# A change to a kernel

A Trainium2 kernel in raw Bass. Each change is traced through the code before it is run; then its result is given, and at the end why.

## The inputs

From the reference program:

~~~python
D_MODEL = 1024
BATCH = 1
SEQ = 512
DEPTH = 2
HEAD_DIM = 64
ROT_DIM = HEAD_DIM // 4
ROPE_THETA = 500000.0
A_GROUPS = ((128, 1), (512, 4), (2048, 16))
A_HEADS = 8
B_HEADS = D_MODEL // (2 * HEAD_DIM)
D_FF = ((8 * D_MODEL // 3 + 255) // 256) * 256
CONV_WIDTH = 3
Q_BLOCK = 128
N_A_LAYERS = DEPTH // 2
N_B_LAYERS = DEPTH - N_A_LAYERS
NORM_EPS = 1e-6
SUBLN_EPS = 1e-5
NEG_INF = -1e30
kernel_name = "yoco_dilated_diffattn_convffn_block"
~~~

The reference program's inputs, by name, type and shape:

~~~text
x: float32 [1, 512, 1024]
c: float32 [1, 1024]
positions: int32 [1, 512]
mod_mix_w: float32 [2, 1024, 3072]
mod_mix_b: float32 [2, 3072]
mod_ffn_w: float32 [2, 1024, 3072]
mod_ffn_b: float32 [2, 3072]
norm_pre_mix: float32 [2, 1024]
norm_post_mix: float32 [2, 1024]
norm_pre_ffn: float32 [2, 1024]
norm_post_ffn: float32 [2, 1024]
ffn_w_gate: float32 [2, 1024, 2816]
ffn_w_up: float32 [2, 1024, 2816]
ffn_conv_w: float32 [2, 3, 2816]
ffn_conv_b: float32 [2, 2816]
ffn_w_down: float32 [2, 2816, 1024]
a_w_qkv: float32 [1, 1024, 4608]
a_w_o: float32 [1, 512, 1024]
kv_norm: float32 [1024]
kv_mod_w: float32 [1024, 2048]
kv_mod_b: float32 [2048]
b_w_k: float32 [1024, 1024]
b_w_v: float32 [1024, 1024]
b_w_q: float32 [1, 1024, 1024]
b_lambda_q1: float32 [1, 64]
b_lambda_k1: float32 [1, 64]
b_lambda_q2: float32 [1, 64]
b_lambda_k2: float32 [1, 64]
b_subln: float32 [1, 128]
b_w_o: float32 [1, 1024, 1024]
~~~

## The kernel

This version passes the check below. Parts that the changes do not touch are left out, as marked.

~~~python
import math
from contextlib import ExitStack
import numpy as np
import concourse.bass as bass
from concourse import mybir
F32 = mybir.dt.float32
F32R = mybir.dt.float32r
BF16 = mybir.dt.bfloat16
I32 = mybir.dt.int32
ALU = mybir.AluOpType
ACT = mybir.ActivationFunctionType
AX = mybir.AxisListType
P = 128
HEAD_DIM = 64
# ... lines 15 to 19 left out
SCORE_SCALE = HEAD_DIM ** -0.5
LAYER_B = 1
LAM_INIT = 0.8 - 0.6 * math.exp(-0.3 * LAYER_B)
CLASSES = 4
# ... lines 24 to 27 left out
        self.stream, self.k, self.step, self.before = stream, k, step, before
class Count:
    def __init__(self, eng):
        self.eng, self.n, self.turn, self.per = eng, {}, None, {}
# ... lines 32 to 36 left out
        per = self.per.get(sig.stream, 0)
        assert per % sig.k == 0 and value > 0, (sig.stream, per, event)
        return sig.sems[event % sig.k], (self.turn * (per // sig.k * sig.step) + value if per else value)
    def done(self, sig, ahead=0):
        return self._number(sig, ahead, 1)
    def here(self, sig, ahead=0):
        event = self.n.get(sig.stream, 0) + ahead
        return sig.sems[event % sig.k], sig.step
    def at(self, stream, k):
        assert self.turn is None or self.per.get(stream, 0) % k == 0, (stream, k)
        return self.n.get(stream, 0) % k
    def passed(self, stream, events=1):
        self.n[stream] = self.n.get(stream, 0) + events
    def loop(self, turns, **per):
        return _Loop(self, turns, per)
class _Loop:
    def __init__(self, count, turns, per):
        self.count, self.turns, self.per = count, turns, per
# ... lines 55 to 58 left out
        c.turn, c.per = self.fori.__enter__(), self.per
# ... lines 60 to 69 left out
        c.turn, c.per = None, {}
        return False
def yoco_trunk(nc, x, c, positions, mod_mix_w, mod_mix_b, mod_ffn_w, mod_ffn_b,
# ... lines 73 to 76 left out
    _, T, D = x.shape
    FF = ffn_w_gate.shape[2]
    DT = D // P
    FT = FF // P
    NT = T // P
    A_INNER = a_w_o.shape[1]
    PAIRS = A_INNER // P
# ... lines 84 to 90 left out
    MIX, FFN, KV = (0, 3 * DT), (6 * DT, 9 * DT), 12 * DT
    NMOD = 14 * DT
    C_ROW, PRE_MIX, POST_MIX, PRE_FFN, POST_FFN, KVN = 0, DT, 3 * DT, 5 * DT, 7 * DT, 9 * DT
    NVEC = 10 * DT
    CONV = 4 * FT
    with ExitStack() as ctx:
        def sb(name, shape, dt=F32, where=ctx):
            return where.enter_context(nc.sbuf_tensor(name, shape, dt))
# ... lines 99 to 103 left out
        macc = sb("macc", [P, DT, P])
        identf = sb("identf", [P, P])
        onesf = sb("onesf", [P, P])
        identb = sb("identb", [P, P], BF16)
        band = sb("band", [P, 7 * P], BF16)
        near = sb("near", [P, 2 * P], BF16)
        causal = sb("causal", [P, T], BF16)
        cosT = sb("cosT", [P, T])
        sinT = sb("sinT", [P, T])
# ... lines 113 to 123 left out
        tmp = sb("tmp", [P, 4, T])
        gb = sb("gb", [P, D])
        nmax = sb("nmax", [P, 2, 2])
        den = sb("den", [P, 4, 2])
        rden = sb("rden", [P, NT, 2])
# ... lines 129 to 132 left out
        Y_SUM, Y_RMS, X_SUM, X_RMS = (stat[:, j * NT:(j + 1) * NT] for j in range(4))
        ffn_mem, l0_mem, l1_mem = ExitStack(), ExitStack(), ExitStack()
        with ffn_mem:
            hhi = sb("hhi", [P, DT, T], F32R, ffn_mem)
            hlo = sb("hlo", [P, DT, T], F32R, ffn_mem)
            ghi = sb("ghi", [P, FT, T], F32R, ffn_mem)
# ... lines 139 to 145 stand in the diff
            prob = sb("prob", [P, 2, 6 * P], F32, l0_mem)
            probT = sb("probT", [P, 2, 6 * P], F32, l0_mem)
# ... lines 148 to 153 stand in the diff
            xn0 = sb("xn0", [P, NT, D], F32, start_mem)
            rows = sb("rows", [P, 4, P], F32, start_mem)
            row1 = sb("row1", [1, 5, P], F32, start_mem)
# ... lines 157 to 159 left out
            ang = sb("ang", [P, 3, T], F32, start_mem)
# ... lines 161 to 170 left out
            qkB1 = sb("qkB1", [P, 2, T], F32, l1_mem)
# ... lines 172 to 191 left out
            return ctx.enter_context(nc.psum_tensor(name, shape, F32))
        ps = pb("ps", [P, 8, T])
        accs, scores, turned, pv_acc = ps[:, 0:3, :], ps[:, 3:5, :], [ps[:, 5, :], ps[:, 6, :]], ps[:, 7, :]
# ... lines 195 to 200 stand in the diff
            return Signal(nc, ctx, name, stream, k, step, before)
        w_landed = signal("w_landed", "chunk", 3, 16)
        hi_ready = signal("hi_ready", "chunk")
        lo_ready = signal("lo_ready", "chunk")
        chunk_used = signal("chunk_used", "chunk")
        acc_free = signal("acc_free", "bank", 3)
        t_ready = signal("t_ready", "tjob")
# ... lines 208 to 214 stand in the diff
        pv_ready = signal("pv_ready", "unit")
        o_out = signal("o_out", "unit", before=1)
        o_square = signal("o_square", "unit1")
        o_var = signal("o_var", "unit1")
# ... lines 219 to 224 stand in the diff
        y_done = signal("y_done", "ydone")
        y_summed = signal("y_summed", "tok")
        y_rms = signal("y_rms", "tok")
# ... lines 228 to 238 left out
        h_ready = signal("h_ready", "h")
# ... lines 240 to 244 left out
        s_chain = signal("s_chain", "schain")
# ... lines 246 to 251 left out
        masks_ready = signal("masks_ready", "masks_ready")
# ... lines 253 to 262 left out
        sines_ready = signal("sines_ready", "sines_ready")
# ... lines 264 to 266 left out
        x_scaled = signal("x_scaled", "x_scaled")
        m_known = signal("m_known", "m_known")
# ... lines 269 to 275 stand in the diff
            return slice(j * P, (j + 1) * P)
        def by_class(ap):
            return ap.rearrange("p (i c) -> p c i", c=CLASSES)
        def classed(ap):
            return ap.rearrange("p (c i) -> p c i", c=CLASSES)
        def score_mask0(cls):
            return band[:, (3 - cls) * P:(3 - cls) * P + T]
        block = ctx.enter_context(nc.Block())
        @block.sync
        def _(sp):
            at = Count(sp)
            def load(src, cols=P):
                sp.wait_ge(*at.done(lo_ready, -3))
                k = src.shape[1]
                dst = raw[:, at.at("chunk", 3), 0:k * cols].rearrange("p (k n) -> p k n", n=cols)
# ... lines 291 to 300 left out
            for dst, src in ((PRE_MIX, norm_pre_mix), (POST_MIX, norm_post_mix), (PRE_FFN, norm_pre_ffn), (POST_FFN, norm_post_ffn)):
                sp.dma_start(rows[dst:dst + 2 * DT, 0, :], src.rearrange("l (r n) -> (l r) n", n=P)).then_inc(*at.here(vec_landed))
            sp.dma_start(rows[KVN:KVN + DT, 0, :], kv_norm.rearrange("(r n) -> r n", n=P)).then_inc(*at.here(vec_landed))
            sp.dma_start(x_tok[:], x[0].rearrange("(t p) d -> p t d", p=P)).then_inc(*at.here(x_landed))
            for j in range(DT):
                sp.dma_start(mstart[:, j], columns(mod_mix_w[0], 2 * P * j, 2 * P)).then_inc(mods_landed[j].sems[0], 16)
            def load_pair(start):
# ... lines 308 to 315 stand in the diff
                    load(columns(ffn_w_gate[layer], ft * P))
                    load(columns(ffn_w_up[layer], ft * P))
                for ft in range(FT):
# ... lines 319 to 338 left out
        def _(pe):
            at = Count(pe)
            def product(out_, w, rhs_hi, rhs_lo, first, last):
                slot, cols = w
                pe.matmul(out_, whi[:, slot, cols], rhs_hi, start=first, stop=False)
                pe.matmul(out_, whi[:, slot, cols], rhs_lo, start=False, stop=False)
                return pe.matmul(out_, wlo[:, slot, cols], rhs_hi, start=False, stop=last)
            def project(rhs, k0, k1, ksteps=DT, first=True, last=True, stride=P, col0=0, done=True, open_=True):
                bank = acc[at.at("bank", 3)]
                slot = at.at("chunk", 3)
                if open_:
                    if first:
                        pe.wait_ge(*at.done(acc_free, -3))
                    pe.wait_ge(*at.done(lo_ready))
                for k in range(k0, k1):
                    mm = product(bank[:], (slot, slice(k * stride + col0, k * stride + col0 + P)), rhs[0](k), rhs[1](k),
                                 first and k == 0, last and k == ksteps - 1)
                if done:
                    mm.then_inc(*at.here(chunk_used))
                    at.passed("chunk")
                    if last:
                        at.passed("bank")
            def keep_warm(n, bank=None):
                for _ in range(n):
                    pe.matmul((pv_acc if bank is None else bank), identb[:], causal[:], start=True, stop=True)
# ... lines 364 to 381 left out
            def tiles(hi, lo, base=0):
                return (lambda k: hi[:, base + k, :]), (lambda k: lo[:, base + k, :])
# ... lines 384 to 389 left out
            def turn_tiles(srcs):
                bank = job()
                for j, s in enumerate(srcs):
                    ins = pe.transpose(bank[:, tile_cols(j)], s, identf[:])
                job_done(ins)
            def mod_columns(n0, n):
                pe.wait_ge(*at.done(m_summed, -1))
                columns_of([macc[:, n0 + j, :] for j in range(n)])
# ... lines 398 to 524 left out
            for j0, j1 in ((0, 3), (3, 5)):
                pe.wait_ge(*at.done(m0_summed, j1 - 1))
                bank = job()
                for j in range(j0, j1):
                    for half in range(2):
                        ins = pe.matmul(bank[:, 2 * (j - j0) + half:2 * (j - j0) + half + 1], macc0[:, 2 * DVE_MODS[j] + half, :],
                                        onesf[:, 0:1], start=True, stop=True)
                job_done(ins)
# ... lines 533 to 603 stand in the diff
                enter((h, h, h), (0, 0, 0))
                for n in range(2 * FT):
                    if n > 2:
                        project(h, 0, DT)
                    ft = n // 2
# ... lines 609 to 683 left out
        def _(act):
            at = Count(act)
            def split_head(ahead=2):
                slot = (at.n.get("chunk", 0) + ahead) % 3
                act.wait_ge(*at.done(w_landed, ahead))
                act.wait_ge(*at.done(chunk_used, ahead - 3))
                act.activation(whi[:, slot, :], raw[:, slot, :], ACT.Copy).then_inc(*at.here(hi_ready, ahead))
            def job_ready():
                act.wait_ge(*at.done(t_ready))
                return turned[at.at("tjob", 2)]
            def job_read(ins):
                ins.then_inc(*at.here(t_free))
                at.passed("tjob")
# ... lines 697 to 787 left out
            for t in range(NT):
                act.activation(junk(0), x_tok[:, t, :], ACT.Square, scale=D ** -0.5,
                               accum_out=X_SUM[:, t:t + 1]).then_inc(*at.here(x_squared))
# ... lines 791 to 793 left out
            for t in range(NT):
                act.activation(xn0[:, t, :], x_tok[:, t, :], ACT.Copy, scale=X_RMS[:, t:t + 1]).then_inc(*at.here(x_scaled))
                at.passed("x_scaled")
            for k in range(DT):
                bank = job_ready()
# ... lines 799 to 805 stand in the diff
            split_head(2)
            at.passed("tjob", 3 + len(PE_MODS) + 3)
            act.wait_ge(*at.done(t_free, -1))
            act.wait_ge(*at.done(m_known))
            for k in range(DT):
                act.activation(hhi[:, k, :], z0[:, k, :], ACT.Identity, scale=presc[:, k:k + 1],
                               bias=modc[:, MIX[0] + k:MIX[0] + k + 1]).then_inc(*at.here(h_hi))
                at.passed("h")
            def read_head_of_o(dst, natural, scale=None):
                bank = job_ready()
                src = classed(bank[:]) if natural is not None else bank[:]
                func = dict(func=ACT.Copy) if scale is None else dict(func=ACT.Copy, scale=scale)
# ... lines 818 to 863 stand in the diff
                    base = layer * CONV
                    act.wait_ge(*at.done(chunk_used))
                    act.activation(tmp[:, 0, :], acc[at.at("bank", 3)], ACT.Identity,
                                   bias=convc[:, base + 3 * FT + ft:base + 3 * FT + ft + 1],
                                   scale=convc[:, base + 2 * FT + ft:base + 2 * FT + ft + 1]).then_inc(*at.here(tap_ready))
                    at.passed("chunk")
                    split_head()
                    act.wait_ge(*at.done(acc_free))
                    act.activation(tmp[:, 1, :], tmp[:, 0, :], ACT.Gelu_apprx_tanh).then_inc(*at.here(gelu_ready))
                    act.wait_ge(*at.done(acc_free, 1))
                    act.activation(ghi[:, ft, :], tmp[:, 2, :], ACT.Copy).then_inc(*at.here(g_hi))
# ... lines 875 to 880 left out
                    if ft in SPREADS:
                        spread_gain(SPREADS.index(ft))
# ... lines 883 to 891 stand in the diff
                def read_v():
                    act.wait_ge(*at.done(chunk_used))
                    act.activation(vB1, acc[at.at("bank", 3)][:], ACT.Copy).then_inc(*at.here(acc_free))
                for s in range(7):
# ... lines 896 to 900 left out
                    if attend and s < 4:
                        n, u = s, s % 2
                        L = (n + 1) * P
# ... lines 904 to 949 left out
        def _(dve):
            at = Count(dve)
            def chain(ins):
                ins.then_inc(*at.here(v_chain))
                dve.wait_ge(*at.done(v_chain))
                at.passed("vchain")
            def split_rest(ahead=2):
                slot = (at.n.get("chunk", 0) + ahead) % 3
                dve.wait_ge(*at.done(hi_ready, ahead))
                head = whi[:, slot, :].bitcast(F32)
                dve.tensor_tensor(wlo[:, slot, :], raw[:, slot, :], head, ALU.subtract).then_inc(*at.here(lo_ready, ahead))
            def job_ready():
                dve.wait_ge(*at.done(t_ready))
                return turned[at.at("tjob", 2)]
            def job_read(ins):
                ins.then_inc(*at.here(t_free))
                at.passed("tjob")
# ... lines 967 to 1047 left out
            def mod_columns(col, n):
                bank = job_ready()
                job_read(dve.tensor_tensor(modc[:, bass.ds(col, n)], bank[:, 0:n], bcol[:, bass.ds(col, n)], ALU.add))
# ... lines 1051 to 1066 left out
            def pre_scale(set_, col, gain):
                chain(dve.scalar_tensor_tensor(presc[:, set_ * DT:(set_ + 1) * DT], modc[:, col + DT:col + 2 * DT], 1.0,
                                               vcol[:, gain:gain + DT], ALU.add, ALU.mult))
            def post_gain(set_, col, gain):
                chain(dve.tensor_tensor(postg[:, set_ * DT:(set_ + 1) * DT], modc[:, col + 2 * DT:col + 3 * DT],
                                        vcol[:, gain:gain + DT], ALU.mult))
# ... lines 1073 to 1149 left out
            for j in PE_MODS:
                ins = dve.tensor_tensor(modc[:, 2 * j:2 * j + 2], modc[:, 2 * j:2 * j + 2], bcol[:, 2 * j:2 * j + 2], ALU.add)
            for chunk in range(3):
                split_rest(chunk)
            for pairs in (DVE_MODS[0:3], DVE_MODS[3:5]):
                bank = job_ready()
                for n, j in enumerate(pairs):
                    ins = dve.tensor_tensor(modc[:, 2 * j:2 * j + 2], bank[:, 2 * n:2 * n + 2], bcol[:, 2 * j:2 * j + 2], ALU.add)
# ... lines 1158 to 1165 left out
            for k in range(DT):
                if k >= 3:
                    dve.wait_ge(*at.done(h_ready, -3))
                dve.tensor_scalar(tmp[:, k % 3, :], z0[:, k, :], presc[:, k:k + 1], modc[:, MIX[0] + k:MIX[0] + k + 1],
                                  ALU.mult, ALU.add).then_inc(*at.here(h_full))
                dve.wait_ge(*at.done(h_full))
                dve.wait_ge(*at.done(h_hi))
                dve.tensor_tensor(hlo[:, k, :], tmp[:, k % 3, :], hhi[:, k, :].bitcast(F32), ALU.subtract).then_inc(*at.here(h_ready))
                at.passed("h")
            dve.wait_ge(*at.done(sines_ready, 1))
            chain(dve.tensor_scalar(sinT[:], sinT[:], small[:, RSIGN:RSIGN + 1], None, ALU.mult))
# ... lines 1177 to 1252 stand in the diff
            gain_diagonal(0, 1, tmp[:, 3, :])
            at.passed("tjob", 2)
            token_stage(PAIRS, buffers_a, [(hhi, hlo, 1, FFN[0])])
            def mod_start(pair):
                return MIX[1] + 2 * pair if pair < 12 else KV + 2 * (pair - 12)
            def ffn(layer, pairs, start, gain):
                def tap(t, ft):
                    col = layer * CONV + t * FT + ft
                    return convc[:, col:col + 1]
                def feature_tile(ft):
                    bank = acc[at.at("bank", 3)]
                    dve.wait_ge(*at.done(tap_ready))
                    for t, shift in ((1, 1), (0, 2)):
                        conv = tmp[:, 0, shift:T]
                        ins = dve.scalar_tensor_tensor(conv, bank[:, 0:T - shift], tap(t, ft), conv, ALU.mult, ALU.add)
# ... lines 1268 to 1319 left out
            def join(n):
                L = (n + 1) * P
# ... lines 1322 to 1328 left out
            def head_body(attend, proj, back, head):
                units = 0
                for s in range(8):
                    if attend and 1 <= s <= 3:
                        join(s - 1)
                    if attend and s < 4:
                        L = (s + 1) * P
                        dve.wait_ge(*at.done(s_ready))
                        dve.tensor_reduce(nmax[:, s % 2, :], scores_of(s, proj)[:, :, 0:L], AX.X, ALU.max, negate=True).then_inc(*at.here(maxed))
# ... lines 1338 to 1340 left out
                    if proj and s == 5:
                        dve.wait_ge(*at.done(qk_hi))
                        at.passed("turnover1")
                        dve.tensor_tensor(klo1[:], qkB1[:, 1, :], khi1[:].bitcast(F32), ALU.subtract)
                        dve.scalar_tensor_tensor(qlo1[:], qkB1[:, 0, :], SCORE_SCALE, qhi1[:].bitcast(F32),
# ... lines 1346 to 1352 stand in the diff
                        at.passed("chunk")
                        at.passed("bank")
# ... lines 1355 to 1388 left out
        def _(pool):
            at = Count(pool)
            def chain(ins):
                ins.then_inc(*at.here(g_chain))
                pool.wait_ge(*at.done(g_chain))
                at.passed("gchain")
# ... lines 1395 to 1417 left out
            def token_stage(norms):
# ... lines 1419 to 1421 left out
                def of_x(t):
                    pool.wait_ge(*at.done(x_summed, t))
                    chain(rms(X_RMS, X_SUM, slice(t, t + 1)))
                    pool.tensor_scalar(rdiag[:, t, :], identf[:], X_RMS[:, t:t + 1], None, ALU.mult).then_inc(*at.here(x_rms, t))
# ... lines 1426 to 1433 left out
            rms(X_RMS, X_SUM, slice(0, NT)).then_inc(*at.here(x_scale))
            def fetch_mod(w, col, half):
                pool.wait_ge(*at.done(m_summed, -2))
# ... lines 1437 to 1455 stand in the diff
                    w, first = ((mod_ffn_w[1], -DT) if layer else (mod_mix_w[1], 0) if pair < 12 else
                                (kv_mod_w, 12) if pair < PAIRS_0 else (mod_ffn_w[1], PAIRS_0))
# ... lines 1458 to 1514 left out
~~~

## The check

Each version is built for the chip and then run in the instruction-level simulator with its race detector on. The run must end, and the outputs must be finite and agree with the reference within bounds. A version can fail by a data race, a semaphore race, a deadlock, NaN or inf, wrong values, a read of memory that it has not written, or a refusal by the build. The simulator fills memory that was never written with NaN and refuses most reads of bytes that still belong to an earlier tile.

## Change 1, to the kernel above

~~~diff
--- before.py
+++ after.py
@@ -139,7 +139,7 @@
             glo = sb("glo", [P, FT, T], F32R, ffn_mem)
         with l0_mem:
             sb("h_area0", [P, 2 * DT, T], F32, l0_mem)
-            qkA = sb("qkA", [P, 6, T], F32, l0_mem)
+            qhi, qlo, khi0, klo0 = (sb(name, [P, 3, T], F32R, l0_mem) for name in ("qhi", "qlo", "khi0", "klo0"))
             vA = sb("vA", [P, 3, NT, P], F32, l0_mem)
             qkB = sb("qkB", [P, 6, T], F32, l0_mem)
             vB = sb("vB", [P, 3, T], F32, l0_mem)
@@ -148,6 +148,7 @@
             osb = sb("osb", [P, NT, P], F32, l0_mem)
             ohi = sb("ohi", [P, PAIRS, T], F32R, l0_mem)
             olo = sb("olo", [P, PAIRS, T], F32R, l0_mem)
+            masks = sb("masks", [P, CLASSES, 10 * P], BF16, l0_mem)
         with ExitStack() as start_mem:
             mstart = sb("mstart", [P, DT, DT, 2 * P], F32, start_mem)
             macc0 = sb("macc0", [P, 2 * DT, P], F32, start_mem)
@@ -195,6 +196,14 @@
         acc = [accs[:, b, :] for b in range(3)]
         def scores_of(s, proj):
             return scores if proj or s % 2 == 0 else accs[:, 0:2, :]
+        pair_scores = ps[:, 2:5, :]
+        flat_scores = pair_scores.rearrange("p b n -> p (b n)")
+        def head_scores(hh):
+            return flat_scores[:, hh * 6 * P:(hh + 1) * 6 * P]
+        def head_prob(p, hh, proj):
+            if proj or p % 2 == 0:
+                return prob[:, hh, :]
+            return qkB[:, 0:3, :].rearrange("p a n -> p (a n)")[:, hh * 6 * P:(hh + 1) * 6 * P]
         def token_bank(t):
             return ps[:, 2 * t:2 * t + 2, :]
         def signal(name, stream, k=1, step=1, before=0):
@@ -208,7 +217,7 @@
         t_free = signal("t_free", "tjob", 2)
         m_landed = signal("m_landed", "mod", 2, 16)
         m_summed = signal("m_summed", "mod", before=2)
-        s_ready = signal("s_ready", "unit")
+        s_ready = signal("s_ready", "unit", before=-8 * PAIRS)
         maxed = signal("maxed", "unit")
         exped = signal("exped", "unit", before=1)
         joined = signal("joined", "unit1")
@@ -219,6 +228,13 @@
         o_rms = signal("o_rms", "unit1")
         o_normed = signal("o_normed", "unit1")
         roped = signal("roped", "rope")
+        pair_free = signal("pair_free", "abank", 2)
+        ps_ready = signal("ps_ready", "punit")
+        close_done = signal("close_done", "punit")
+        qk_heads = signal("qk_heads", "gsplit")
+        qk_rests = signal("qk_rests", "gsplit")
+        table_natural = signal("table_natural", "table_natural")
+        masks_laid = signal("masks_laid", "masks_laid")
         b_to_a = signal("b_to_a", "turnover")
         qk_hi = signal("qk_hi", "turnover1")
         diag_ready = signal("diag_ready", "diag")
@@ -269,7 +285,6 @@
         m0_summed = signal("m0_summed", "m0_summed")
         stored = signal("stored", "stored", 1, 16)
         KINDS = [(g, w) for g in range(3) for w in (1, 0, 2)]
-        A_TJOBS = 3 + 2 * 8 + 1
         VECS, TABLES, ROWS = 6, 7, 6
         PE_MODS, DVE_MODS = (0, 2, 5), (1, 3, 4, 6, 7)
         def tile_cols(j):
@@ -308,8 +323,8 @@
                 for g, w in KINDS:
                     load(columns(a_w_qkv[0][:, (g * 3 + w) * A_INNER:(g * 3 + w + 1) * A_INNER], start))
             load_pair(0)
-            with at.loop(PAIRS - 1, chunk=9) as turn:
-                load_pair(turn * P + P)
+            for pair in range(1, PAIRS):
+                load_pair(pair * P)
             load_rows(a_w_o[0], PAIRS)
             def load_ffn(layer):
                 def gate_up(ft):
@@ -533,71 +548,109 @@
             pe.wait_ge(*at.done(lam_ready))
             bank = job()
             job_done(pe.matmul(bank[:, 0:1], onesf[0:1, :], lams[0:1, 4:5], start=True, stop=True))
-            def pair_body(attend, proj):
+            def first_pair():
                 h = tiles(hhi, hlo)
-                for s in range(10):
-                    if proj and not attend and s == 0:
-                        project_three(h)
-                    elif attend and proj and s == 8:
-                        project(h, 0, DT // 2, done=False)
-                    elif proj and s < 9 and (attend or s > 2):
-                        project(h, 0, DT)
-                    if attend and s == 0:
-                        for g in range(3):
-                            if g == 0:
-                                pe.wait_ge(*at.done(acc_free, -2 if proj else -1))
-                            if g == 0 and not proj:
-                                pe.wait_ge(*at.done(acc_free, -2))
-                                pe.wait_ge(*at.done(acc_free, -3))
-                            turn_tiles([vB[:, g, tile_cols(t)] for t in range(NT)])
-                        pe.wait_ge(*at.done(b_to_a))
-                        at.passed("turnover")
-                    if attend and s < 8:
-                        hh, cls = s // 4, s % 4
-                        r = slice(hh * HEAD_DIM, (hh + 1) * HEAD_DIM)
-                        sc = scores_of(s, proj)
-                        pe.wait_ge(*at.done(exped, -1 if proj or s == 0 else -2))
-                        pe.matmul(sc[:, 0, :], identb[:], score_mask0(cls), start=True, stop=False)
-                        pe.matmul(sc[:, 0, :], qkA[r, 0, tile_cols(cls)], qkA[r, 1, :], start=False, stop=True)
-                        pe.matmul(sc[:, 1, 0:2 * P], identb[:], near[:], start=True, stop=False, skip_group_check=True)
-                        for g in (1, 2):
-                            mm = pe.matmul(sc[:, 1, tile_cols(g - 1)], qkA[r, 2 * g, tile_cols(cls)],
-                                           qkA[r, 2 * g + 1, tile_cols(cls)], start=False, stop=(g == 2), skip_group_check=True)
-                        mm.then_inc(*at.here(s_ready))
-                        at.passed("unit")
-                    if attend and not proj and s < 9:
-                        keep_warm(2, acc[2])
-                    if attend and 1 <= s <= 8:
-                        u = (s - 1) % 2
-                        pe.wait_ge(*at.done(exped, -2 if s < 8 else -1))
-                        turn_tiles([prob[:, u, tile_cols(e)] for e in range(4)])
-                        turn_tiles([prob[:, u, tile_cols(e)] for e in (4, 5)])
-                    if attend and proj and s == 8:
-                        project(h, DT // 2, DT, open_=False)
-                    if attend and 2 <= s <= 9:
-                        u, hh, cls = (s - 2) % 2, (s - 2) // 4, (s - 2) % 4
-                        back = -4 if s <= 8 else -2
-                        pe.wait_ge(*at.done(t_free, back))
-                        pe.wait_ge(*at.done(t_free, back + 1))
-                        unit = {True: -3, False: -2}[s < 8] if s < 9 else -1
-                        pe.wait_ge(*at.done(o_out, unit - 1))
-                        cols = slice(hh * HEAD_DIM, (hh + 1) * HEAD_DIM)
-                        vs = [vA[:, 0, e, cols] for e in range(4)] + [vA[:, g, cls, cols] for g in (1, 2)]
-                        for e, v in enumerate(vs):
-                            mm = pe.matmul(pv_acc[:, 0:HEAD_DIM], probT[:, u, tile_cols(e)], v, start=(e == 0), stop=(e == 5))
-                        mm.then_inc(*at.here(pv_ready, unit))
-                if attend:
-                    at.passed("mod", DT)
-                    mod_columns(0, 4)
-                    mod_columns(4, 4)
-                if attend:
-                    pe.wait_ge(*at.done(o_out, -1))
-                    turn_tiles([osb[:, t, :] for t in range(NT)])
-            pair_body(False, True)
-            pe.wait_ge(*at.done(masks_ready))
-            with at.loop(PAIRS - 1, chunk=9, bank=9, tjob=A_TJOBS + 2, unit=8, turnover=1, mod=DT):
-                pair_body(True, True)
-            pair_body(True, False)
+                project_three(h)
+                for n in range(6):
+                    project(h, 0, DT)
+            def attend_pair(proj, first):
+                h = tiles(hhi, hlo)
+                def part(half):
+                    bank = ps[:, at.at("abank", 2), :]
+                    slot = at.at("chunk", 3)
+                    if half == 0:
+                        pe.wait_ge(*at.done(pair_free, -2))
+                        pe.wait_ge(*at.done(lo_ready))
+                    for k in range(half * DT // 2, (half + 1) * DT // 2):
+                        mm = product(bank, (slot, slice(k * P, (k + 1) * P)), h[0](k), h[1](k), k == 0, k == DT - 1)
+                    if half:
+                        mm.then_inc(*at.here(chunk_used))
+                        at.passed("chunk")
+                        at.passed("abank")
+                def group_scores(hh, g, cls, passes):
+                    r = slice(hh * HEAD_DIM, (hh + 1) * HEAD_DIM)
+                    for n in passes:
+                        q, k = ((qhi, khi0), (qhi, klo0), (qlo, khi0))[n]
+                        keys = slice(0, T) if g == 0 else tile_cols(cls)
+                        out_ = pair_scores[:, 2 * hh, :] if g == 0 else pair_scores[:, 1, tile_cols(2 * hh + g - 1)]
+                        mm = pe.matmul(out_, q[r, g, tile_cols(cls)], k[r, g, keys], start=(n == 0 and (g == 0 or (g, hh) == (1, 1))), stop=(n == 2), skip_group_check=True)
+                    return mm
+                def scores_pair(p):
+                    if p:
+                        pe.wait_ge(*at.done(maxed, 2 * p - 1))
+                    for wide, close in ((0, 1), (1, 0)):
+                        for n in range(3):
+                            group_scores(wide, 0, p, (n,))
+                            if wide and n == 0:
+                                pe.wait_ge(*at.done(close_done, p))
+                            for g in (1, 2):
+                                mm = group_scores(close, g, p, (n,))
+                        mm.then_inc(*at.here(ps_ready if wide else close_done, p))
+                def turn_prob(p, hh):
+                    pe.wait_ge(*at.done(exped, 2 * p + hh))
+                    src = head_prob(p, hh, proj)
+                    turn_tiles([src[:, tile_cols(e)] for e in range(4)])
+                    turn_tiles([src[:, tile_cols(e)] for e in (4, 5)])
+                def values(p, hh, back):
+                    pe.wait_ge(*at.done(t_free, back))
+                    pe.wait_ge(*at.done(t_free, back + 1))
+                    pe.wait_ge(*at.done(o_out, 2 * p + hh - 1))
+                    cols = slice(hh * HEAD_DIM, (hh + 1) * HEAD_DIM)
+                    wide, close = [vA[:, 0, e, cols] for e in range(4)], [vA[:, g, p, cols] for g in (1, 2)]
+                    for e, v in enumerate(close + wide if hh else wide + close):
+                        mm = pe.matmul(pv_acc[:, cols], probT[:, hh, tile_cols(e)], v, start=(e == 0), stop=(e == 5))
+                    mm.then_inc(*at.here(pv_ready, 2 * p + hh))
+                if first:
+                    for b in range(3):
+                        pe.wait_ge(*at.done(acc_free, -1 - b))
+                else:
+                    pe.wait_ge(*at.done(pair_free, -1))
+                    pe.wait_ge(*at.done(pair_free, -2))
+                for g in range(3):
+                    turn_tiles([vB[:, g, tile_cols(t)] for t in range(NT)])
+                pe.wait_ge(*at.done(qk_rests, 2))
+                at.passed("gsplit", 3)
+                if proj:
+                    for p in range(CLASSES):
+                        scores_pair(p)
+                        part(0)
+                        if p:
+                            values(p - 1, 1, -2)
+                        part(1)
+                        turn_prob(p, 0)
+                        part(0)
+                        turn_prob(p, 1)
+                        part(1)
+                        values(p, 0, -4)
+                    part(0)
+                    values(3, 1, -2)
+                    part(1)
+                else:
+                    scores_pair(0)
+                    for p in range(CLASSES):
+                        if p < 3:
+                            scores_pair(p + 1)
+                        keep_warm(2, acc[0])
+                        turn_prob(p, 0)
+                        if p:
+                            values(p - 1, 1, -4)
+                        keep_warm(2, acc[0])
+                        turn_prob(p, 1)
+                        values(p, 0, -4)
+                    keep_warm(4, acc[0])
+                    values(3, 1, -2)
+                at.passed("unit", 2 * CLASSES)
+                at.passed("punit", CLASSES)
+                at.passed("mod", DT)
+                mod_columns(0, 4)
+                mod_columns(4, 4)
+                pe.wait_ge(*at.done(o_out, -1))
+                turn_tiles([osb[:, t, :] for t in range(NT)])
+            first_pair()
+            for pair in range(PAIRS):
+                attend_pair(pair < PAIRS - 1, pair == 0)
+            for b in range(2):
+                pe.wait_ge(*at.done(pair_free, -1 - b))
             token_stage(ohi, olo, PAIRS, (tmp[:, 2, :], tmp[:, 3, :]))
             def ffn(pairs, norms):
                 h = tiles(hhi, hlo)
@@ -799,7 +852,7 @@
                 job_read(act.activation(classed(z0[:, k, :]), by_class(bank), ACT.Copy))
             act.wait_ge(*at.done(angles_ready))
             for dst, j in ((sinT, 0), (cosT, 1)):
-                act.activation(dst[:], ang[:, j, :], ACT.Sin).then_inc(*at.here(sines_ready))
+                act.activation(classed(dst[:]), by_class(ang[:, j, :]), ACT.Sin).then_inc(*at.here(sines_ready))
                 at.passed("sines_ready")
             split_head(0)
             split_head(1)
@@ -818,46 +871,78 @@
                 act.activation(dst, src, **func).then_inc(*at.here(s_chain))
                 at.passed("schain")
                 at.passed("tjob")
-            def pair_body(attend, proj, pair):
-                def read_v(s):
+            def heads_of_qk(g):
+                at.passed("rope", 2)
+                act.wait_ge(*at.done(roped, -1))
+                act.activation(khi0[:, g, :], qkB[:, 2 * g + 1, :], ACT.Copy)
+                act.activation(qhi[:, g, :], qkB[:, 2 * g, :], ACT.Copy, scale=SCORE_SCALE).then_inc(*at.here(qk_heads))
+                at.passed("gsplit")
+            def first_pair():
+                for s in range(9):
                     if s % 3 == 2:
                         act.wait_ge(*at.done(chunk_used))
-                        act.activation(vB[:, s // 3, :], acc[at.at("bank", 3)][:], ACT.Copy).then_inc(*at.here(acc_free))
+                        act.activation(vB[:, s // 3, :], acc[at.at("bank", 3)], ACT.Copy).then_inc(*at.here(acc_free))
                     at.passed("chunk")
                     at.passed("bank")
-                for s in range(10):
-                    if proj and s < (8 if attend else 9):
-                        read_v(s)
-                        if not attend:
-                            split_head()
-                    if attend and s == 0:
-                        for g in range(3):
-                            bank = job_ready()
-                            job_read(act.activation(vA[:, g].rearrange("p t n -> p (t n)"), bank[:], ACT.Copy))
-                    if attend and s < 8:
-                        u = s % 2
-                        act.wait_ge(*at.done(maxed))
-                        act.activation(prob[:, u, :], scores_of(s, proj).rearrange("p b n -> p (b n)")[:, 0:6 * P], ACT.Exp,
-                                       bias=nmax[:, u, 0:1], accum_out=den[:, s % 4, 0:1]).then_inc(*at.here(exped))
-                        at.passed("unit")
-                    if attend and 1 <= s <= 8:
-                        u = (s - 1) % 2
-                        for c0, c1 in ((0, 4 * P), (4 * P, 6 * P)):
-                            bank = job_ready()
-                            job_read(act.activation(probT[:, u, c0:c1], bank[:, 0:c1 - c0], ACT.Copy))
-                    if attend and proj and s == 8:
-                        read_v(s)
-                    if attend and proj and s < 9:
-                        split_head()
-                if attend:
-                    at.passed("tjob", 2)
-                    dst = ohi[:, bass.ds(pair, 1), :].rearrange("p a (i c) -> p (a c) i", c=CLASSES)
-                    read_head_of_o(dst, True)
+                    split_head()
+                    if s == 3:
+                        act.wait_ge(*at.done(masks_ready))
+                        act.wait_ge(*at.done(h_ready, -1))
+                        for cls in range(CLASSES):
+                            for copy in range(2):
+                                act.activation(masks[:, cls, copy * 6 * P:copy * 6 * P + 4 * P], score_mask0(cls), ACT.Copy)
+                            ins = act.activation(masks[:, cls, 4 * P:6 * P], near[:], ACT.Copy)
+                        ins.then_inc(*at.here(masks_laid))
+                for g in range(3):
+                    heads_of_qk(g)
+            def attend_pair(proj, pair):
+                def exp(p):
+                    for hh in range(2):
+                        src = head_prob(p, hh, proj)
+                        act.wait_ge(*at.done(maxed, 2 * p + hh))
+                        act.activation(src, src, ACT.Exp, scale=-1.0, bias=nmax[:, hh, p % 2:p % 2 + 1],
+                                       accum_out=den[:, p, hh:hh + 1]).then_inc(*at.here(exped, 2 * p + hh))
+                def read_prob(hh):
+                    for c0, c1 in ((0, 4 * P), (4 * P, 6 * P)):
+                        bank = job_ready()
+                        job_read(act.activation(probT[:, hh, c0:c1], bank[:, 0:c1 - c0], ACT.Copy))
+                def chunk(s):
+                    if s % 3 == 2:
+                        act.wait_ge(*at.done(chunk_used))
+                        act.activation(vB[:, s // 3, :], ps[:, at.at("abank", 2), :], ACT.Copy).then_inc(*at.here(pair_free))
+                    at.passed("chunk")
+                    at.passed("abank")
+                    split_head()
+                for g in range(3):
+                    bank = job_ready()
+                    job_read(act.activation(vA[:, g].rearrange("p t n -> p (t n)"), bank, ACT.Copy))
+                if proj:
+                    for p in range(CLASSES):
+                        exp(p)
+                        chunk(2 * p)
+                        read_prob(0)
+                        read_prob(1)
+                        chunk(2 * p + 1)
+                        if p == 3:
+                            for g in range(3):
+                                heads_of_qk(g)
+                    chunk(8)
+                else:
+                    exp(0)
+                    for p in range(CLASSES):
+                        if p < 3:
+                            exp(p + 1)
+                        read_prob(0)
+                        read_prob(1)
+                at.passed("unit", 2 * CLASSES)
+                at.passed("tjob", 2)
+                read_head_of_o(classed_o(ohi, pair), True)
+            def classed_o(a, pair):
+                return a[:, pair, :].rearrange("p (i c) -> p c i", c=CLASSES)
             act.preload_act_table(ACT.Exp)
-            pair_body(False, True, 0)
-            with at.loop(PAIRS - 1, chunk=9, bank=9, tjob=A_TJOBS + 2, unit=8, schain=1) as turn:
-                pair_body(True, True, turn)
-            pair_body(True, False, PAIRS - 1)
+            first_pair()
+            for pair in range(PAIRS):
+                attend_pair(pair < PAIRS - 1, pair)
             token_stage(PAIRS, buffers_a, [(hhi, 1, FFN[0])], True)
             def ffn(layer, pairs):
                 def feature_tile(ft):
@@ -883,9 +968,15 @@
                 act.preload_act_table(ACT.Gelu_apprx_tanh)
                 for ft in range(FT):
                     feature_tile(ft)
+                    if layer == 0 and ft in (12, 13):
+                        table = (cosT, sinT)[ft - 12]
+                        act.activation(by_class(tmp[:, 3, :]), classed(table[:]), ACT.Copy).then_inc(*at.here(table_natural))
+                        act.wait_ge(*at.done(table_natural))
+                        act.activation(table[:], tmp[:, 3, :], ACT.Copy).then_inc(*at.here(table_natural, 1))
+                        act.wait_ge(*at.done(table_natural, 1))
+                        at.passed("table_natural", 2)
             ffn(0, PAIRS_0)
             token_stage(FT, buffers_ffn, [(khi, 2, KV), (hhi, 3, MIX[1])])
-            at.passed("rope", 6 * PAIRS)
             act.preload_act_table(ACT.Exp)
             def head_body(attend, proj, back, head):
                 units = 0
@@ -1177,76 +1268,94 @@
             dve.tensor_scalar(cosT[:], cosT[:], small[:, RMASK:RMASK + 1], small[:, RKEEP:RKEEP + 1], ALU.mult, ALU.add).then_inc(*at.here(tables_ready))
             dve.wait_ge(*at.done(tables_ready))
             partner = [(i + ROT_HALF) % (2 * ROT_HALF) if i < 2 * ROT_HALF else i for i in range(32)]
-            def rope(dst, classes):
-                bank = acc[at.at("bank", 3)]
+            def rope(dst, bank, free):
                 part, whole = tmp[:, 0, :], tmp[:, 1, :]
                 dve.wait_ge(*at.done(chunk_used))
                 dve.wait_ge(*at.done(roped, -1))
-                if classes:
-                    dve.tensor_tensor(classed(whole), classed(bank[:]), by_class(cosT[:]), ALU.mult)
-                else:
-                    dve.tensor_tensor(whole, bank[:], cosT[:], ALU.mult)
-                dve.stream_shuffle(part, bank[:], partner).then_inc(*at.here(acc_free))
-                dve.wait_ge(*at.done(acc_free))
-                if classes:
-                    chain(dve.tensor_tensor(classed(part), classed(part), by_class(sinT[:]), ALU.mult))
-                else:
-                    chain(dve.tensor_tensor(part, part, sinT[:], ALU.mult))
+                dve.tensor_tensor(whole, bank, cosT[:], ALU.mult)
+                dve.stream_shuffle(part, bank, partner).then_inc(*at.here(free))
+                dve.wait_ge(*at.done(free))
+                chain(dve.tensor_tensor(part, part, sinT[:], ALU.mult))
                 dve.tensor_tensor(dst, part, whole, ALU.add).then_inc(*at.here(roped))
                 at.passed("rope")
-            def turn_over(dst, src, groups):
-                dve.wait_ge(*at.done(roped, -1))
-                to, from_ = (a[:].rearrange("p (g w) n -> p g w n", g=groups) for a in (dst, src))
-                dve.tensor_scalar(to[:, :, 0], from_[:, :, 0], SCORE_SCALE, None, ALU.mult)
-                dve.tensor_copy(to[:, :, 1], from_[:, :, 1]).then_inc(*at.here(b_to_a))
-                at.passed("turnover")
-            def pair_body(attend, proj, pair, mod_col):
-                for s in range(10):
-                    if proj and s < 9:
-                        g, kind = KINDS[s]
-                        if kind != 2:
-                            rope(qkB[:, 2 * g + kind, :], True)
-                        at.passed("chunk")
-                        at.passed("bank")
-                        if not attend:
-                            split_rest()
-                    if attend and s < 8:
-                        dve.wait_ge(*at.done(s_ready))
-                        dve.tensor_reduce(nmax[:, s % 2, 0:1], scores_of(s, proj).rearrange("p b n -> p (b n)")[:, 0:6 * P],
-                                          AX.X, ALU.max, negate=True).then_inc(*at.here(maxed))
-                        at.passed("unit")
-                    if attend and proj and s < 8:
-                        split_rest()
-                    if attend and 2 <= s <= 9:
-                        hh, cls = (s - 2) // 4, (s - 2) % 4
-                        unit = -3 if s < 8 else s - 10
-                        dve.wait_ge(*at.done(pv_ready, unit))
-                        chain(dve.reciprocal(rden[:, 0, 0:1], den[:, cls, 0:1]))
-                        dve.tensor_scalar(osb[:, cls, hh * HEAD_DIM:(hh + 1) * HEAD_DIM], pv_acc[:, 0:HEAD_DIM],
-                                          rden[:, 0, 0:1], None, ALU.mult).then_inc(*at.here(o_out, unit))
-                    if attend and proj and s == 8:
-                        split_rest()
-                    if attend and 1 <= s <= 8:
-                        mod_half(macc, (s - 1) // 2, (s - 1) % 2)
-                if attend:
-                    at.passed("tjob", A_TJOBS - 1)
+            def rests_of_qk(g):
+                dve.wait_ge(*at.done(qk_heads))
+                dve.tensor_tensor(klo0[:, g, :], qkB[:, 2 * g + 1, :], khi0[:, g, :].bitcast(F32), ALU.subtract)
+                dve.scalar_tensor_tensor(qlo[:, g, :], qkB[:, 2 * g, :], SCORE_SCALE, qhi[:, g, :].bitcast(F32),
+                                         ALU.mult, ALU.subtract).then_inc(*at.here(qk_rests))
+                at.passed("gsplit")
+            def first_pair():
+                for s in range(9):
+                    g, kind = KINDS[s]
+                    if kind != 2:
+                        rope(qkB[:, 2 * g + kind, :], acc[at.at("bank", 3)], acc_free)
+                    at.passed("chunk")
+                    at.passed("bank")
+                    split_rest()
+                for g in range(3):
+                    rests_of_qk(g)
+                dve.wait_ge(*at.done(masks_laid))
+            def attend_pair(proj, pair, mod_col):
+                def maxima(p):
+                    dve.wait_ge(*at.done(ps_ready, p))
+                    for hh in range(2):
+                        dve.tensor_tensor_reduce(head_prob(p, hh, proj), head_scores(hh), masks[:, p, hh * 4 * P:hh * 4 * P + 6 * P], -1.0, 3e38,
+                                                 ALU.add, ALU.min, nmax[:, hh, p % 2:p % 2 + 1]).then_inc(*at.here(maxed, 2 * p + hh))
+                def chunk(s):
+                    g, kind = KINDS[s]
+                    if kind != 2:
+                        if s == 0:
+                            dve.wait_ge(*at.done(qk_rests, -1))
+                        rope(qkB[:, 2 * g + kind, :], ps[:, at.at("abank", 2), :], pair_free)
+                    at.passed("chunk")
+                    at.passed("abank")
+                    split_rest()
+                def normalised(p, hh):
+                    dve.wait_ge(*at.done(pv_ready, 2 * p + hh))
+                    cols = slice(hh * HEAD_DIM, (hh + 1) * HEAD_DIM)
+                    chain(dve.reciprocal(rden[:, 0, 0:1], den[:, p, hh:hh + 1]))
+                    dve.tensor_scalar(osb[:, p, cols], pv_acc[:, cols], rden[:, 0, 0:1], None, ALU.mult).then_inc(*at.here(o_out, 2 * p + hh))
                 if proj:
-                    turn_over(qkA, qkB, 3)
-                if attend:
-                    mod_columns(mod_col, 4)
-                    mod_columns(mod_col + 4, 4)
-                    bank = job_ready()
-                    dve.wait_ge(*at.done(s_chain))
-                    at.passed("schain")
-                    hi, lo = (a[:, bass.ds(pair, 1), :].rearrange("p a (i c) -> p (a c) i", c=CLASSES) for a in (ohi, olo))
-                    job_read(dve.tensor_tensor(lo, classed(bank[:]), hi.bitcast(F32), ALU.subtract))
-            pair_body(False, True, 0, None)
-            with at.loop(PAIRS - 1, chunk=9, bank=9, rope=6, tjob=A_TJOBS + 2, unit=8, turnover=1, mod=DT, schain=1,
-                         vchain=14 + DT * (DT // 2 - 1)) as turn:
-                pair_body(True, True, turn, turn * DT + FFN[0])
-            pre_scale(1, FFN[0], PRE_FFN)
-            post_gain(1, FFN[0], POST_FFN)
-            pair_body(True, False, PAIRS - 1, MIX[0] + 2 * DT)
+                    for p in range(CLASSES):
+                        maxima(p)
+                        chunk(2 * p)
+                        if p:
+                            normalised(p - 1, 1)
+                        mod_half(macc, p, 0)
+                        chunk(2 * p + 1)
+                        normalised(p, 0)
+                        mod_half(macc, p, 1)
+                    for g in range(3):
+                        rests_of_qk(g)
+                    chunk(8)
+                    normalised(3, 1)
+                else:
+                    maxima(0)
+                    for p in range(CLASSES):
+                        if p < 3:
+                            maxima(p + 1)
+                        if p:
+                            normalised(p - 1, 1)
+                        mod_half(macc, p, 0)
+                        normalised(p, 0)
+                        mod_half(macc, p, 1)
+                    normalised(3, 1)
+                at.passed("unit", 2 * CLASSES)
+                at.passed("punit", CLASSES)
+                at.passed("tjob", 3 + 4 * 2 * CLASSES // 2)
+                mod_columns(mod_col, 4)
+                mod_columns(mod_col + 4, 4)
+                bank = job_ready()
+                dve.wait_ge(*at.done(s_chain))
+                at.passed("schain")
+                hi, lo = (a[:, pair, :].rearrange("p (i c) -> p c i", c=CLASSES) for a in (ohi, olo))
+                job_read(dve.tensor_tensor(lo, classed(bank), hi.bitcast(F32), ALU.subtract))
+            first_pair()
+            for pair in range(PAIRS):
+                if pair == PAIRS - 1:
+                    pre_scale(1, FFN[0], PRE_FFN)
+                    post_gain(1, FFN[0], POST_FFN)
+                attend_pair(pair < PAIRS - 1, pair, FFN[0] + pair * DT if pair < PAIRS - 1 else MIX[0] + 2 * DT)
             dve.wait_ge(*at.done(t_free, -1))
             post_gain(0, MIX[0], POST_MIX)
             gain_diagonal(0, 0, tmp[:, 2, :])
@@ -1346,7 +1455,7 @@
                                                  ALU.mult, ALU.subtract).then_inc(*at.here(b_to_a))
                         at.passed("turnover")
                     if proj and s in (1, 3):
-                        rope(qkB1[:, 1 if s == 1 else 0, :], False)
+                        rope(qkB1[:, 1 if s == 1 else 0, :], acc[at.at("bank", 3)], acc_free)
                     if attend and s == 3:
                         join(3)
                     if proj and s in (1, 3, 5):
@@ -1437,19 +1546,12 @@
                 src = w[half * DT // 2 * P:(half + 1) * DT // 2 * P, bass.ds(col, 2 * P)].rearrange("(k p) n -> p k n", p=P)
                 pool.dma_start(mraw[:, at.at("mod", 2)], src).then_inc(*at.here(m_landed))
                 at.passed("mod")
-            def pair_body(proj, w=None, col=None):
-                for s in range(9):
-                    if w is not None and s < DT:
-                        fetch_mod(w, col + s // 2 * (2 * P), s % 2)
-                    if proj:
-                        at.passed("bank")
-                if proj:
-                    at.passed("turnover")
-            pair_body(True)
-            with at.loop(PAIRS - 1, bank=9, turnover=1, mod=DT) as turn:
-                pair_body(True, mod_ffn_w[0], turn * D)
-            pair_body(False, mod_mix_w[0], 2 * D)
-            at.passed("tjob", PAIRS * (A_TJOBS + 2))
+            for pair in range(PAIRS):
+                for half in range(DT):
+                    if pair < PAIRS - 1:
+                        fetch_mod(mod_ffn_w[0], pair * D + half // 2 * (2 * P), half % 2)
+                    else:
+                        fetch_mod(mod_mix_w[0], 2 * D + half // 2 * (2 * P), half % 2)
             token_stage(True)
             def ffn(layer):
                 def fetch_pair(pair):
~~~

### Trace

1. Diff in order.
 - SBUF: `qkA` becomes `qhi, qlo, khi0, klo0` (F32R, [P,3,T] each); `masks` [P,4,1280] bf16 is added.
 - PSUM views: scores are banks 2-4 (`pair_scores`), projections alternate banks 0/1 (`abank`), transposes keep 5/6, PV keeps 7.
 - Signals: `pair_free` (k=2), `ps_ready`, `close_done`, `qk_heads`, `qk_rests`, `table_natural`, `masks_laid`; `s_ready` gets `before=-8*PAIRS`.
 - sp, PE, ACT, DVE and Pool: layer-0 loops unrolled, on PE, ACT and DVE into `first_pair` and `attend_pair`.
 - Tables `sinT/cosT` are stored in class order, then put back in natural order at ft 12 and 13. Pool drops its `bank`, `turnover` and `tjob` passes.

2. Space. FT=22, PAIRS=4. ffn_mem is 16384+16384+45056+45056=122880 bytes per partition. l0_mem is now 32768+24576+6144+12288+6144+6144+6144+2048+8192+8192+10240=122880. The two stacks share addresses, so the peak does not rise above ffn_mem.

3. Do the moved l0 buffers trample live start_mem bytes? `qkB` is at 63488-75776 over the `mstart` tail, `macc0` and the head of `xn0`; `vB` (75776-81920) lies over `xn0`. `macc0` is read by the PE job whose bank DVE reads through `job_ready()`, before rope. `xn0` is transposed by PE before ACT writes `z0`, which precedes `hhi`, h_ready and `chunk_used`. `masks` (112640 up) may lie over `z0` or other left-out buffers; ACT first waits `at.done(h_ready, -1)`, the last z0 read by DVE.

4. New operand legality. `tensor_tensor_reduce` takes one PSUM input (`head_scores`) and one SBUF input (`masks`), so VectorE's limit of one PSUM tensor input holds. Output and accumulator are fp32 SBUF. It reads 768 contiguous columns over two banks, as the old reduce did. With scale -1 and min it stores -(s+m) and the minimum, -max. Exp with `scale=-1.0, bias=nmax` gives exp(s-max). The Trainium skill does not describe this instruction's argument order.

5. Layout. hh=0 covers flat 0:768 = wide, close; mask 0:768 = wide, near. hh=1 covers 768:1536 = close (bank 3, tiles 2 and 3), wide; mask 512:1280 = near, wide. `values` uses `close + wide if hh`. All agree.

6. Bits in bank 3. Only (g,hh)=(1,1), n=0 has start=True, and it is the first write there. It clears the bank's bits; tiles 3, 0 and 1 then overwrite at n=0 and add at n=1,2. Banks 2 and 4 start themselves. Does another row tile write bank 3 meanwhile? hh=1 close uses rows 64-127, hh=0 close rows 0-63; the skill's PSUM page says different row tiles must not write one bank together. `pe.wait_ge(*at.done(close_done, p))` stands before the first hh=0 close matmul. Between units PE waits `maxed` 2p-1, which follows ps_ready. Across pairs, the exped 7 wait in `turn_prob(3,1)` serves.

7. PSUM handover. `attend_pair(first)` waits acc_free -1,-2,-3, freeing banks 0-2 before scores and `part`. Later `part(0)` waits pair_free -2, the previous user of that bank. Nine events per pair is odd, but PE, ACT and DVE each pass `abank` nine times, 27 in all, so parity agrees. DVE and ACT share a semaphore; event n+2 is incremented only after PE has waited for event n. keep_warm writes bank 0 after events 26 and 25 were waited.

8. tjob counts. PE: 3+16+2+1=22. ACT: 3+16, passed 2, one in `read_head_of_o`: 22. DVE: 3+4*2*4//2=19, two mod_columns, one: 22. `values(p,0,-4)` follows four jobs, so -4,-3 are head 0's. `values(p-1,1,-2)` comes before the new turns; in the last pair -4 comes after two new jobs. All name the right reads.

9. unit counts: maxed, exped, pv_ready and o_out each get 8 per pair with offset 2p+hh, and all three engines pass 8. s_ready gets none in layer 0. The numbering lines are left out; an offset of -32 makes event 32 ask for 1 if `before` is additive.

10. Run proj p=1 for deadlock. PE scores waits maxed 1; DVE gave it in maxima(0). DVE waits ps_ready 1, then chunk 2's chunk_used. PE does part(0), then `values(0,1)` waits o_out 0, given by normalised(0,0) in the previous turn. turn_prob waits exped 2, which ACT gives before its chunk(2). Chunk 3 ends after the turns, while ACT is in read_prob before its chunk(3). p=3: ropes finish at s=7; ACT then does heads, DVE rests, and PE reaches chunk 8. No cycle.

11. Last pair: scores(p+1) is issued before turns of p. Does maxima(p+1) overwrite `prob` or nmax of p-1? ps_ready(p+1) follows `turn_prob(p-1,1)` on PE, and PE finished waiting exped 2p-1. Odd p use qkB; ACT's reads of it are covered by DVE's `qk_heads` wait, and PE no longer reads qkB.

12. Overwrites of qhi/khi0 for the next pair: ACT has waited maxed 7, after all scores of p=3. DVE's qkB rewrite follows qk_heads and `qk_rests, -1`. PE waits qk_rests event 2 of its own pair. probT: t_ready for the new turn follows the old `values` on PE.

13. Removed `masks_ready` on PE: ACT waits it at s==3, before qk_heads, then qk_rests reaches PE. DVE waits masks_laid. Ordering holds.

14. Tables: h is in class order already, since z0 was written `classed`, so plain multiplication fits. At ft 12/13 `by_class(tmp[:,3])` from `classed(table)` restores natural order, with waits between. Printed FFN lines use tmp 0-2; other uses of tmp 3 in the FFN are in left-out lines.

15. Pool's removed passes: no printed Pool wait after them uses bank, turnover or tjob, but lines 1458-1514 are left out. ACT's removed 6*PAIRS rope pass equals heads_of_qk's 2*3*4=24.

16. Nothing traced fails. The riskiest new access is the two row tiles in bank 3, closed by the `close_done` wait. What remains is the new reduce instruction and left-out counter users. The forecast is a pass.

Verdict before the run: it passes the check (chance of passing: 70 in 100).

### Result

The version passed the check. It also gave the right result on a Trainium2 chip.

## Why change 1 passed

A near version failed with a data race:

~~~text
PsumBankConflict: PSUM bank conflict (core 0): PE WRITE(ps) and the earlier PE WRITE(ps) both use PSUM bank 3, partitions 0-31, and nothing orders them: the earlier instruction is PE instruction #337 and engine PE is only synchronized with PE instructions through #320. PSUM collision: two Tensor Engine matmuls from different row tiles (stationary operands at SBUF partitions 64 and 0, tiling mode 64x128) write the same PSUM bank quadrant (partitions 0-127 and 0-127) without ordering. The PE array runs different row tiles of one tiling mode concurrently; on trn2 this is NRT error 1004 (PSUM_COLLISION) at 4 or more fp32 columns per matmul and silently wrong sums at 1-2 columns.
[cut]
~~~

From that version to this one:

~~~diff
--- before.py
+++ after.py
@@ -231,4 +231,5 @@
         pair_free = signal("pair_free", "abank", 2)
         ps_ready = signal("ps_ready", "punit")
+        close_done = signal("close_done", "punit")
         qk_heads = signal("qk_heads", "gsplit")
         qk_rests = signal("qk_rests", "gsplit")
@@ -573,15 +574,17 @@
                         keys = slice(0, T) if g == 0 else tile_cols(cls)
                         out_ = pair_scores[:, 2 * hh, :] if g == 0 else pair_scores[:, 1, tile_cols(2 * hh + g - 1)]
-                        mm = pe.matmul(out_, q[r, g, tile_cols(cls)], k[r, g, keys], start=(n == 0), stop=(n == 2), skip_group_check=True)
+                        mm = pe.matmul(out_, q[r, g, tile_cols(cls)], k[r, g, keys], start=(n == 0 and (g == 0 or (g, hh) == (1, 1))), stop=(n == 2), skip_group_check=True)
                     return mm
                 def scores_pair(p):
                     if p:
                         pe.wait_ge(*at.done(maxed, 2 * p - 1))
-                    for a, b in ((0, 1), (1, 0)):
+                    for wide, close in ((0, 1), (1, 0)):
                         for n in range(3):
-                            group_scores(a, 0, p, (n,))
+                            group_scores(wide, 0, p, (n,))
+                            if wide and n == 0:
+                                pe.wait_ge(*at.done(close_done, p))
                             for g in (1, 2):
-                                mm = group_scores(b, g, p, (n,))
-                    mm.then_inc(*at.here(ps_ready, p))
+                                mm = group_scores(close, g, p, (n,))
+                        mm.then_inc(*at.here(ps_ready if wide else close_done, p))
                 def turn_prob(p, hh):
                     pe.wait_ge(*at.done(exped, 2 * p + hh))
@@ -975,5 +978,4 @@
             ffn(0, PAIRS_0)
             token_stage(FT, buffers_ffn, [(khi, 2, KV), (hhi, 3, MIX[1])])
-            at.passed("rope", 6 * PAIRS)
             act.preload_act_table(ACT.Exp)
             def head_body(attend, proj, back, head):
~~~

The riskiest place is PSUM bank 3. Both heads' close scores go there: `pair_scores[:, 1, tile_cols(2 * hh + g - 1)]`. Head 1 takes its stationary operand from partitions 64-127 and head 0 from 0-63, so they are different row tiles. The Trainium skill's PSUM page says different row tiles must not write one bank at the same time, and that software must keep them apart.

Here head 1's six close matmuls come first and the last increments `close_done`. PE then runs `pe.wait_ge(*at.done(close_done, p))` before head 0's first close matmul. The near version had neither the increment nor the wait. Its message names PE writes to bank 3 with stationary operands at 64 and 0, PE instruction #337 unordered, and PE synchronized only through #320. The two are likely a head-1 and a head-0 close matmul. Later units of a pair are held by the `maxed` wait.

The start flag in the same lines matters too. By the PSUM page, a start clears the written bits of the whole bank in the quadrants written. With `start=(n == 0)` on every close group, each later start would clear the earlier groups' bits, so a following pass would overwrite instead of add (not run separately). Now only `(g, hh) == (1, 1)` starts bank 3; the other three tiles find clear bits, overwrite, then add.

The trace in hindsight. The forecast was right, and step 6 decided it: it traced both the row-tile order and the single start in bank 3.

Step 10 is false in "DVE waits ps_ready 1, then chunk 2's chunk_used". `KINDS[2]` has kind 2, so DVE skips `rope` and only waits `hi_ready` in `split_rest`; ACT waits that `chunk_used`. Step 11 is false in "PE no longer reads qkB": in the last pair `turn_prob` reads it through `head_prob` for p = 1 and 3.

Step 4's argument order was a guess that the result supports. Steps 9, 14 and 15 rested partly on left-out lines; the pass shows no fault there.

To carry over. When matmuls of one tiling mode from different partition halves are made to share a PSUM bank and quadrant, check that a wait or an explicit drain separates the two row tiles and, where several accumulation groups are open there at once, that only the first matmul issued there carries the start flag.
